# A change to a kernel

A Trainium2 kernel in Tile. Each change is traced through the code before it is run; then its result is given, and at the end why.

## The inputs

From the reference program:

~~~python
D_MODEL = 1024
BATCH = 1
SEQ = 512
DEPTH = 1
CHUNK = 64
N_META = 16
PAD_FRONT = CHUNK - N_META
SSD_EXPAND = 2
SSD_INNER = SSD_EXPAND * D_MODEL
SSD_HEAD_DIM = 64
SSD_HEADS = SSD_INNER // SSD_HEAD_DIM
SSD_GROUPS = 8
SSD_HPG = SSD_HEADS // SSD_GROUPS
SSD_STATE = 128
SSD_CONV = 4
SSD_GN = SSD_GROUPS * SSD_STATE
SSD_XBC = SSD_INNER + 2 * SSD_GN
POOL_WIDTH = D_MODEL
POOL_WINDOWS = (2, 4, 8, 16)
POOL_GROUPS = len(POOL_WINDOWS)
POOL_GROUP_DIM = POOL_WIDTH // POOL_GROUPS
N_BRANCH = 2
COL_Z = 0
COL_XBC = COL_Z + SSD_INNER
COL_DT = COL_XBC + SSD_XBC
COL_POOL = COL_DT + SSD_HEADS
COL_GATE = COL_POOL + POOL_WIDTH
IN_COLS = COL_GATE + N_BRANCH * D_MODEL
N_EXPERTS = 16
N_EXPERT_GROUPS = 4
EXPERTS_PER_GROUP = N_EXPERTS // N_EXPERT_GROUPS
TOP_K = 2
D_EXPERT = 512
DN_ALPHA = (2.0 * DEPTH) ** 0.25
DN_BETA = (8.0 * DEPTH) ** -0.25
LN_EPS = 1e-5
RMS_EPS = 1e-5
kernel_name = "hybrid_ssd_pool_moe_deepnorm"
~~~

The reference program's inputs, by name, type and shape:

~~~text
x: float32 [1, 512, 1024]
meta_tokens: float32 [16, 1024]
ln_in_g: float32 [1024]
ln_in_b: float32 [1024]
w_router: float32 [1024, 16]
w_in: float32 [1, 1024, 9248]
conv_w: float32 [1, 4, 4096]
conv_b: float32 [1, 4096]
dt_bias: float32 [1, 32]
a_log: float32 [1, 32]
d_skip: float32 [1, 32]
ssd_norm_w: float32 [1, 2048]
w_ssd_out: float32 [1, 2048, 1024]
w_pool: float32 [1, 4, 256, 256]
pool_scale: float32 [1, 1024]
b_gate: float32 [1, 2048]
w_out: float32 [1, 1024, 1024]
ln1_g: float32 [1, 1024]
ln1_b: float32 [1, 1024]
w_exp_gate: float32 [1, 16, 1024, 512]
w_exp_up: float32 [1, 16, 1024, 512]
w_exp_down: float32 [1, 16, 512, 1024]
ln2_g: float32 [1, 1024]
ln2_b: float32 [1, 1024]
~~~

## The kernel

This version passes the check below. Parts that the changes do not touch are left out, as marked.

~~~python
import itertools
import math
from contextlib import ExitStack
import concourse.bass as bass
import concourse.tile as tile
from concourse import mybir
from concourse._compat import with_exitstack
from concourse.masks import make_identity
F32 = mybir.dt.float32
F32R = mybir.dt.float32r
BF = mybir.dt.bfloat16
I32 = mybir.dt.int32
U32 = mybir.dt.uint32
AF = mybir.ActivationFunctionType
OP = mybir.AluOpType
AX = mybir.AxisListType
ENG = mybir.EngineType
D = 1024
NM = 16
S = 512
# ... lines 21 to 33 left out
NE = 16
DE = 512
ALPHA = 2.0 ** 0.25
LN_EPS = 1e-5
EPS2 = LN_EPS / ALPHA ** 2
RMS_EPS = 1e-5
NT = S // 128
NX = 10
CAP = 96
# ... lines 43 to 68 left out
SG = 1
EV = (0, 3, 2)
NPRE = 4
FAR = 65536
SEED = float(0x5F3759DF) - 2.0 ** 22 - 2.0 ** 31
class InOrder:
    def __init__(self, tc, eng):
        self.tc, self.eng = tc, eng
    def __getattr__(self, name):
        f = getattr(self.eng, name)
        return lambda *a, **k: self.tc.keep_in_program_order(f(*a, **k))
@with_exitstack
def hybrid_kernel(ctx, tc, x, meta_tokens, ln_in_g, ln_in_b, w_router, w_in, conv_w, conv_b,
# ... lines 82 to 84 left out
    V, A, G, T, Q = nc.vector, nc.scalar, nc.gpsimd, nc.tensor, nc.sync
# ... lines 86 to 90 left out
    def bcast_row(v, n):
        return bass.AP(tensor=v.tensor, offset=v.offset, ap=[[0, 128], [1, n]])
    consts = ctx.enter_context(tc.tile_pool(name="consts", bufs=1))
    dram = ctx.enter_context(tc.tile_pool(name="dram", bufs=1, space=bass.MemoryType.DRAM))
    rawp = ctx.enter_context(tc.tile_pool(name="raw", bufs=RP))
    ga = ctx.enter_context(tc.tile_pool(name="ga", bufs=1))
# ... lines 97 to 100 left out
    h1_dram = dram.tile([S, D], F32, name="h1_dram")
    s_dram = dram.tile([4, 128, 2, S], F32, name="s_dram")
    o_dram = dram.tile([S, D], F32, name="o_dram")
# ... lines 104 to 107 left out
    G.affine_select(out=mask, in_=mask, pattern=[[1, 128]], compare_op=OP.is_ge, fill=0.0,
                    base=0, channel_multiplier=-1)
# ... lines 110 to 114 left out
    G.affine_select(out=tri, in_=onesb, pattern=[[1, 128]], compare_op=OP.is_ge, fill=0.0,
                    base=-1, channel_multiplier=-1)
    exact = dict(allow_small_or_imprecise_dtypes=True)
    iota_r = consts.tile([128, 128], F32, name="iota_r")
    G.iota(iota_r, pattern=[[1, 128]], base=0, channel_multiplier=0, **exact)
    tokc = consts.tile([128, NT], F32, name="tokc")
    G.iota(tokc, pattern=[[128, NT]], base=-FAR, channel_multiplier=1, **exact)
    tokf = consts.tile([128, NT], F32, name="tokf")
    G.iota(tokf, pattern=[[128, NT]], base=0, channel_multiplier=1, **exact)
    rev4 = consts.tile([128, 4], F32, name="rev4")
    G.iota(rev4, pattern=[[-1, 4]], base=4, channel_multiplier=0, **exact)
    ohs = consts.tile([128, NT, NE], BF, name="ohs")
# ... lines 127 to 131 left out
    jc, epsc, epsq, ixl = (few[:, i:i + 1] for i in range(4))
# ... lines 133 to 139 left out
    wsl = consts.tile([128, NE], F32, name="wsl")
    ixq = [consts.tile([128, NE], I32, name=f"ixq{i}") for i in range(2)]
    wq = [consts.tile([128, NE], F32, name=f"wq{i}") for i in range(2)]
    rest = consts.tile([128, NT], I32, name="rest")
# ... lines 144 to 154 left out
    def rsqrt_steps(r, u, hv, src, scale, eps):
        yield V.tensor_scalar(hv, src, 0.5 * scale, 0.5 * eps, op0=OP.mult, op1=OP.add)
        yield V.tensor_scalar(r.bitcast(I32), hv.bitcast(I32), -0.5, SEED, op0=OP.mult, op1=OP.add)
        for _ in range(3):
            if r.shape[1] == 1:
                yield V.tensor_scalar(u, r, r, hv, op0=OP.mult, op1=OP.mult)
            else:
                yield V.tensor_mul(u, r, r)
                yield V.tensor_mul(u, u, hv)
            if r.shape[1] == 1:
                yield V.tensor_scalar(r, u, -1.5, r, op0=OP.add, op1=OP.mult)
            else:
                yield V.scalar_tensor_tensor(r, u, -1.5, r, op0=OP.add, op1=OP.mult)
    def run(steps):
        for _ in steps:
            pass
    def weave(*steps):
        steps = list(steps)
        while steps:
            steps = [s_ for s_ in steps if next(s_, None) is not None]
    def ln_stats(pool, v, rows=128, e=LN_EPS):
        st = pool.tile([128, 2, 6], F32, name="st", tag="st", bufs=2)
# ... lines 177 to 179 left out
    def ln_scale(pool, st, rows=128, e=LN_EPS, between=None):
        mv = pool.tile([128, 8], F32, name="mv", tag="mv", bufs=2)
        mean, var, r, u, nb, hv = (mv[:rows, i:i + 1] for i in range(6))
# ... lines 183 to 189 left out
    wsp = ctx.enter_context(tc.tile_pool(name="wsp", bufs=3, side="right"))
# ... lines 191 to 203 left out
    def split(src, n=1, E=None, copies=None):
# ... lines 205 to 207 left out
    def split_to(wh, wl, src, n=1, E=None, copies=None):
# ... lines 209 to 220 left out
    def gather(dst, src, ix):
        n = ix.shape[0]
        return G.indirect_dma_start(out=dst[:n], out_offset=None, in_=src, in_offset=off(ix), **lim(src))
    with ExitStack() as p1:
# ... lines 225 to 246 left out
            t = rawp.tile([128, KT, n], F32, name="raw", tag="raw")
# ... lines 248 to 285 left out
        st, yst, yend = {}, {}, {}
# ... lines 287 to 297 left out
            r = rawp.tile([128, KT, 256], F32, name="raw", tag="raw")
# ... lines 299 to 322 left out
        hd = hd_s.enter_context(tc.tile_pool(name="head", bufs=1, side="right"))
# ... lines 324 to 339 left out
        def rows(v, r0, n):
# ... lines 341 to 354 left out
        last_ = {}
        def evac_h(dst, src, k, n):
# ... lines 357 to 363 left out
            E = G if k % 4 < EV[1] else V
# ... lines 365 to 370 left out
        def stats(v, n, o):
            s_ = hd.tile([128, 2, 6], F32, name="st", tag="st", bufs=3)
            for h in range(2):
                V.bn_stats(s_[:n, h, :], v[:n, h * 512:(h + 1) * 512])
            V.bn_aggr(o[:n], s_[:n])
        def chain(i, scale):
            yield from rsqrt_steps(rq[i][:, 0], rq[i][:, 1], rq[i][:, 2], ab[i][:, :, 1], scale, LN_EPS)
        def norm(v, n, i, c):
            V.tensor_scalar(v[:n], v[:n], ab[i][:n, c, 0:1], rq[i][:n, 0, c:c + 1],
                            op0=OP.subtract, op1=OP.mult)
        plain = V, A, G
        V, A, G = (InOrder(tc, e_) for e_ in plain)
        wdr = rawp.tile([128, KT, 4, HEADS], F32, name="raw", tag="raw")
# ... lines 384 to 395 left out
        for t in (2, 3):
            a_ = ab[1][:, t - 2, :]
            nm = sums_[:, t - 2:t - 1]
# ... lines 399 to 424 left out
        for t in (2, 3):
            nm, r, nb = sums_[:, t - 2:t - 1], rq[1][:, 0, t - 2:t - 1], rq[1][:, 3, t - 2:t - 1]
# ... lines 427 to 438 left out
        V, A, G = plain
# ... lines 440 to 449 left out
        for ins in last_.values():
# ... lines 451 to 462 left out
        V.tensor_scalar(du, de, 1.0, None, op0=OP.add)
# ... lines 464 to 466 left out
        V.tensor_scalar(dq, dd, 0.0, None, op0=OP.is_equal)
# ... lines 468 to 472 left out
        V.scalar_tensor_tensor(dv, dv, 0.0, du, op0=OP.max, op1=OP.add)
# ... lines 474 to 476 left out
        V.tensor_scalar(de, dv, acol, None, op0=OP.mult)
# ... lines 478 to 482 left out
        for c0, n in chunks:
            A.activation(dq[:, c0:c0 + n], du[:, c0:c0 + n], AF.Exp, scale=-1.0,
                         bias=du[:, c0 + n - 1:c0 + n])
# ... lines 486 to 517 left out
        def g_pool(gi):
            MARK(f"pool{gi}")
            r = load_win(COL_POOL + gi * 256, 256) if gi else None
            rp = rawp.tile([128, 2, 256], F32, name="raw", tag="raw")
# ... lines 522 to 543 left out
            ze = ga.tile([128, 4, S], F32, name="ze")
            sg = [ze[:, j, :] for j in range(2)]
# ... lines 546 to 558 left out
        for ins in last_.values():
# ... lines 560 to 564 left out
        wr = rawp.tile([128, 3, KT, NE], F32, name="raw", tag="raw")
# ... lines 566 to 582 left out
        def ssd_a(g):
# ... lines 584 to 589 left out
            ze = ga.tile([128, 4, S], F32, name="ze")
# ... lines 591 to 620 left out
            XP = ga.tile([128, 2, NT, 256], F32, name="XP")
# ... lines 622 to 652 left out
            st[g].append((M, ze, X, prev))
        def ssd_b(g):
            MARK(f"ssdb{g}")
            xs, Bt, Ct, (M, ze, X, prev) = st.pop(g)
            zs, ea = ze[:, :2, :], ze[:, 2:, :]
            ys = []
            for j in range(2):
                dg = ss()
                of = ss()
                for c in range(NT):
                    T.matmul(of[:, c * 128:(c + 1) * 128], lhsT=prev[:, c, j * 128:(j + 1) * 128],
# ... lines 664 to 670 left out
                V.tensor_mul(y, of, ea[:, j, :])
                V.scalar_tensor_tensor(y, xs[j][:, NM:], col(C_DS + 2 * g + j), y,
                                       op0=OP.mult, op1=OP.add)
                V.tensor_add(y, y, dg)
                V.tensor_mul(y, y, zs[:, j, :])
                ys.append(y)
# ... lines 677 to 679 left out
            for j in range(2):
                A.activation(sq[j], ys[j], AF.Square)
                nw = col(C_NW + 2 * g + j)
                ends = [A.activation(yH[:, j, :], ys[j], AF.Copy, scale=nw).ins,
                        V.scalar_tensor_tensor(yL[:, j, :], ys[j], nw, yH[:, j, :],
                                               op0=OP.mult, op1=OP.subtract).ins]
            ends.append(V.tensor_add(sq[0], sq[0], sq[1]).ins)
# ... lines 687 to 693 left out
            run(rsqrt_steps(r, u, ve, pr[:, :NT], 1.0 / 256, RMS_EPS))
            yst[g] = (yH, yL, r)
        def g_out(g, wgt=None, ts=range(NT), ps2=()):
            MARK(f"out{g}")
            yH, yL, rstd = yst[g]
            wh, wl = wgt or out_w(g)
            for t, hf in [(t, hf) for t in ts for hf in range(2)]:
# ... lines 701 to 710 left out
                if (t, hf) in POOLED.get(g, ()):
                    f = pre[npre[0] % NPRE][:, :512]
                    npre[0] += 1
                    A.activation(f, ps, AF.Copy, scale=rstd[:, t:t + 1])
# ... lines 715 to 717 left out
                else:
                    last_[V] = V.scalar_tensor_tensor(a, ps, rstd[:, t:t + 1], a, op0=OP.mult, op1=OP.add).ins
        def out_w(g):
            r = rawp.tile([128, 2, D], F32, name="raw", tag="raw")
            Q.dma_start(r, w_ssd_out[0, g * 256:(g + 1) * 256, :].rearrange("(j p) c -> p j c", p=128))
# ... lines 723 to 725 left out
        for q in range(4):
            sg = gate_pair(q)
            gate(COL_GATE + q * 256, C_BG + 2 * q, [sg[:, j, :] for j in range(2)])
            Q.dma_start(s_dram[q], sg)
# ... lines 730 to 746 left out
        for q in range(4):
            sg = gate_pair(q)
            A.dma_start(sg, s_dram[q])
            sg0.append(sg)
# ... lines 751 to 754 left out
        def wo_half(hf):
            for u in range(2):
                r = rawp.tile([128, 4, 512], F32, name="raw", tag="raw")
                Q.dma_start(r, w_out[0, u * 512:(u + 1) * 512, hf * 512:(hf + 1) * 512]
                            .rearrange("(j p) c -> p j c", p=128))
                if hf:
                    with ExitStack() as late:
                        for ins in yend[GROUPS - 1]:
                            late.enter_context(tc.issue_after(ins))
                        wo[hf].append(wcols(split(r)))
                else:
                    if u:
                        w0 = hpool.tile([128, 4, 512], F32R, name="wo", tag="hL0")
                        w1 = [hpool.tile([128, 2, 512], F32R, name="wo", tag=f"hL{i}") for i in (1, 2)]
                        for i in range(2):
                            c = slice(2 * i, 2 * i + 2)
                            split_to(w0[:, c], w1[i], r[:, c], E=[G])
                        wo[hf].append(wcols([w0]) + [[t[:, k, :] for t in w1 for k in range(2)]])
                    else:
# ... lines 774 to 776 left out
                        wo[hf].append(wcols(w))
        wo_half(0)
        mixT = []
        def mix(t):
            MARK(f"mix{t}")
            c = slice(t * 128, (t + 1) * 128)
            mt = ga.tile([128, 2, KT, 128], F32R, name="mt", tag=("ze", "XP", "yHL", "M")[t])
            mixT.append(mt)
            for i in range(2):
                k4 = slice(4 * i, 4 * i + 4)
# ... lines 787 to 793 left out
                last_[A] = A.copy(mt[:, 0, k4], m).ins
                (G if (t, i) in MS else V).tensor_sub(mt[:, 1, k4], m, mt[:, 0, k4])
        def out_mm(t, hf, stages=None, at=()):
            pso = (ss() if PX == 2 else mm()[:, PX, :]) if (t, hf) == (0, 0) else psC.tile([128, 512], F32, name="pso")
            ops = [(k, w, i) for k in range(KT) for w, i in ((0, 0), (1, 0), (0, 1))]
            for n, (k, w, i) in enumerate(ops):
                for r in [r for m, r in at if m == n]:
                    next(stages[r])
                MARK(f"wo{t}{hf}")
# ... lines 803 to 816 left out
        lnp = p1.enter_context(tc.tile_pool(name="lnp", bufs=2, reuse_waits="tile"))
        vt = [lnp.tile([128, D], F32, name=f"v{t}", bufs=1) for t in range(NT)]
        g1B = lnp.tile([128, D], F32, name="g1B", bufs=1)
        b1B = lnp.tile([128, D], F32, name="b1B", bufs=1)
        rawx = [ctx.enter_context(tc.tile_pool(name=f"rawx{i}", bufs=1, side="right", reuse_waits="tile"))
                for i in range(RX)]
        wg, wu, wd = w_exp_gate[0], w_exp_up[0], w_exp_down[0]
        order = [g * 4 + k for k in range(4) for g in range(4)]
        first = rawx[RX - 1].tile([128, 4, 512], F32, name="raw", tag="raw")
        xT = hpool.tile([128, KT, 128], F32, name="xT", tag="hL1")
        xg1 = hpool.tile([128, D], F32, name="xg1", tag="hL2")
        hb = hpool.tile([128, 2, 2048], F32, name="hb", tag="hH")
        early = [hpool.tile([128, 4, 512], F32, name="rawh", tag="hL0"), hb[:, 0, :].rearrange("p (k c) -> p k c", k=4)]
        with tc.high_priority():
            G_ = InOrder(tc, G)
            for t in range(NT):
                G_.dma_start(vt[t], h_dram[t * 128:(t + 1) * 128, :])
            rows2(G_, first, wu[order[0]], 512)
            G_.dma_start(g1B, bcast_row(ln1_g, D))
            last_[G] = G_.dma_start(b1B, bcast_row(ln1_b, D)).ins
        with tc.issue_after(last_[G]):
            G.memset(xg1[:, 768:], 0.0)
            for i, pat in enumerate(([[32, 2], [0, 2], [1, 32]], [[0, 4], [1, 32]])):
                sel = xg1[:, 512 + 128 * i:640 + 128 * i]
                G.iota(sel, pattern=pat, base=64 * i, channel_multiplier=0, **exact)
                V.tensor_scalar(sel, sel, tokf[:, 0:1], None, op0=OP.is_equal)
        with tc.issue_after(last_[A]):
            A.activation(few[:, 6:7], epsc, AF.Exp)
        wg_ = [early[0], wsp.tile([128, 4, 512], F32, name="raww", tag="wh3", bufs=1)]
        wu_ = [early[1], first]
        for r, src, r0 in ((wg_[1], wg[order[0]], 512), (wg_[0], wg[order[0]], 0), (wu_[0], wu[order[0]], 0)):
            rows2(Q, r, src, r0)
        iw = ss()[:, :2 * NE]
        def small(name, n=1, dt=F32):
            return lnp.tile([128, n], dt, name=name, tag=name, bufs=1)
        sta = [lnp.tile([128, 2, 6], F32, name=f"sta{t}", bufs=1) for t in range(NT)]
        def post(t, hf, pso):
            c = slice(hf * 512, (hf + 1) * 512)
            V.scalar_tensor_tensor(vt[t][:, c], vt[t][:, c], ALPHA, pso, op0=OP.mult, op1=OP.add)
            V.bn_stats(sta[t][:, hf, :], vt[t][:, c])
        def rmax(o, i):
            V.tensor_reduce(out=o, in_=i, op=OP.max, axis=AX.X)
        def router(t):
            MARK(f"router{t}")
            v = vt[t]
            hT = lnp.tile([128, KT, 128], F32, name="hT", bufs=1)
            for i in range(2):
# ... lines 864 to 867 left out
                yield
                MARK(f"router{t}")
# ... lines 870 to 872 left out
            with tc.high_priority(offset=HP1) if t == NT - 1 else ExitStack():
                lg, mn = small("lg", NE), small("mn")
                mean, r, nb = ln_scale(lnp, sta[t], between=lambda mean: V.scalar_tensor_tensor(
                    lg, wsum, mean, pl[:, :NE], op0=OP.mult, op1=OP.subtract))
                V.scalar_tensor_tensor(lg, lg, r, wbias, op0=OP.mult, op1=OP.subtract)
                h1 = v
                V.tensor_reduce(out=mn, in_=lg, op=OP.min, axis=AX.X)
                e8 = small("e8", 32).rearrange("p (g c e) -> p g c e", g=4, c=2)
                ex = A.activation(e8, lg.rearrange("p (g e) -> p g e", g=4)[:, :, None, :].to_broadcast([128, 4, 2, 4]),
                             AF.Exp, scale=-1.0, bias=mn)
                exs.append(ex.ins)
                with tc.issue_after(ex.ins):
                    A.activation(v, v, AF.Identity, bias=nb, scale=r)
                if t < NT - 1:
                    G.dma_start(h1_dram[t * 128:(t + 1) * 128, :], h1)
                else:
                    with tc.issue_after(ex.ins):
                        A.dma_start(h1_dram[t * 128:(t + 1) * 128, :], h1)
                e4 = e8[:, :, 0, :]
                ef = e8.rearrange("p g c e -> p g (c e)")
                pr6 = small("pr6", 24).rearrange("p (g e) -> p g e", g=4)
                V.tensor_add(pr6[:, :, 0:4], ef[:, :, 0:4], ef[:, :, 1:5])
                V.tensor_add(pr6[:, :, 4:6], ef[:, :, 0:2], ef[:, :, 2:4])
                gs, gm, gq, gx = small("gs", 4), small("gm"), small("gq", 4), small("gx")
                rmax(gs, pr6)
                rmax(gm, pr6.rearrange("p g e -> p (g e)"))
                V.scalar_tensor_tensor(gq, gs, gm, rev4, op0=OP.is_equal, op1=OP.mult)
                rmax(gx, gq)
                ms = small("ms", NE)
                V.scalar_tensor_tensor(ms.rearrange("p (g e) -> p g e", g=4),
                                       rev4[:, :, None].to_broadcast([128, 4, 4]), gx, e4,
                                       op0=OP.is_equal, op1=OP.mult)
                m8, i8, fi = small("m8", 8), small("i8", 8, U32), small("fi", 2)
                V.max(out=m8, in_=ms)
                V.max_index(out=i8, in_max=m8, in_values=ms)
                V.tensor_copy(fi, i8[:, 0:2])
                oh = [oha[:, t, k, :] for k in range(2)]
                V.tensor_scalar(oh[0], iota_r[:, :NE], fi[:, 0:1], None, op0=OP.is_equal)
                V.scalar_tensor_tensor(ohs[:, t, :], iota_r[:, :NE], fi[:, 1:2], oh[0],
# ... lines 912 to 919 stand in the diff
            for q in range(t):
                T.matmul(pr[:, :NE], lhsT=onesb, rhs=ohs[:, q, :], start=(q == 0), stop=False)
            T.matmul(pr[:, :NE], lhsT=tri, rhs=ohs[:, t, :], start=(t == 0), stop=True)
            R0 = xg1[:, t * 128:(t + 1) * 128]
            e0 = slice(order[0], order[0] + 1)
            with tc.high_priority():
                r0_ins.append(V.scalar_tensor_tensor(R0, iota_r, pr[:, e0], ohs[:, t, e0].to_broadcast([128, 128]),
                                                     op0=OP.is_equal, op1=OP.mult).ins)
            R0s.append(R0)
            yield
            MARK(f"router{t}")
            with tc.high_priority(offset=HP2) if t >= NT - 2 else ExitStack():
                jk = small("jk", 2 * NE)
                den = small("den")
                V.tensor_add(den, m8[:, 0:1], m8[:, 1:2])
                V.reciprocal(den, den)
                V.tensor_scalar(wts[:, t, :], m8[:, 0:2], den, 1.0 / ALPHA, op0=OP.mult, op1=OP.mult)
                for k in range(2):
                    to = small(f"to{k}", 2 * NE)
                    A.activation(to[:, :NE], oh[k], AF.Copy, scale=tokc[:, t:t + 1])
                    A.activation(to[:, NE:], oh[k], AF.Copy, scale=wts[:, t, k:k + 1])
                    rk = rank[:, t, k:k + 1]
                    V.scalar_tensor_tensor(jk[:, k * NE:(k + 1) * NE], oh[k], 1.0, pr[:, :NE],
                                           op0=OP.mult, op1=OP.mult, accum_out=rk)
                    R = lnp.tile([128, 128], F32, name="R", tag=f"R{k}", bufs=1)
                    V.tensor_scalar(R, iota_r, rk, None, op0=OP.is_equal)
                    T.matmul(iw, lhsT=R, rhs=to, start=(t == 0 and k == 0), stop=(t == NT - 1 and k == 1))
            yield
        def x_out(ps, n):
            for k in range(KT):
                o, p = xT[:, k, :n], ps[k // 4][:, k % 4, :n]
                g, b = (gb1[:, i, k:k + 1] for i in range(2))
                if k < 4:
                    A.activation(o, p, AF.Identity, bias=b, scale=g)
                else:
                    last_[V] = V.tensor_scalar(o, p, g, b, op0=OP.mult, op1=OP.add).ins
        def place(t):
            MARK("place")
            if not xps:
                xps.extend(psC.tile([128, 4, 128], F32, name="pso") for _ in range(2))
            for k in range(KT):
                T.matmul(xps[k // 4][:, k % 4, :CAP], lhsT=cols2(vt[t], k), rhs=R0s[t][:, :CAP],
                         start=(t == 0 and k % 4 == 0), stop=(t == NT - 1 and k % 4 == 3))
        def quad(p, lhs, rhs, m, **kw):
            for j in range(4):
                last_['PE'] = T.matmul(p[BK * j:BK * (j + 1), m], lhsT=lhs(j), rhs=rhs(j), **kw).ins
        def gu(ws, ps=None):
            MARK("gu")
            if ps is None:
                ps = psG.tile([128, 256], F32, name="gu")
            for n in range(KT):
                w, k = ws[n // 4], n % 4
                quad(ps, lambda j: xT[:, n, BK * (j // 2):BK * (j // 2) + BK],
                     lambda j: w[:, k, 256 * (j % 2):256 * (j % 2) + 256], slice(0, 256),
                     start=(n == 0), stop=(n == KT - 1))
            return ps
# ... lines 976 to 980 left out
        T_, T = T, InOrder(tc, T)
        for hf in range(2):
            for t in range(1 - hf, NT):
                post(t, hf, out_mm(t, hf, stages, AT[t] if hf else ()))
        for r in LASTS:
            if isinstance(r, str):
                place(int(r))
            else:
                next(stages[r])
        with tc.high_priority():
            x_out(xps, CAP)
        pg0 = gu(wg_, psC.tile([128, 512], F32, name="pso")[:, :256])
        def to_idx(dst, src):
            return V.tensor_scalar(dst, src, float(FAR), None, op0=OP.add)
        MARK("idx")
        ix_ins = to_idx(idx, iw[:, :NE]).ins
        iws = small("iws", 2 * NE)
        V.tensor_copy(iws, iw)
        A.copy(wsl, iw[:, NE:])
        pq = ss()
        for i in range(2):
            sel = xg1[:, 512 + 128 * i:640 + 128 * i]
            T.matmul(pq[:, 2 * NE * i:2 * NE * (i + 1)], lhsT=sel, rhs=iws, start=True, stop=True)
            V.tensor_scalar(ixq[i], pq[:, 2 * NE * i:2 * NE * i + NE], 2.0 + 2.0 * i, few[:, 4 + i:5 + i],
                            op0=OP.mult, op1=OP.add)
            V.tensor_copy(wq[i], pq[:, 2 * NE * i + NE:2 * NE * (i + 1)])
        g1 = gather(xg1, h1_dram[:, :], idx[:CAP, order[1]:order[1] + 1]).ins
        pn = ss()
        for q in range(NT):
            T.matmul(pn[:, :NE], lhsT=onesb, rhs=ohs[:, q, :], start=(q == 0), stop=(q == NT - 1))
# ... lines 1011 to 1013 left out
        c1 = V.tensor_copy(ctab, cnt[0:1]).ins
        T = T_
        with tc.issue_after(c1), tc.issue_after(g1):
            for t in range(NT):
                V.tensor_mul(vt[t], vt[t], g1B)
                V.tensor_add(vt[t], vt[t], b1B)
                G.dma_start(o_dram[t * 128:(t + 1) * 128, :], vt[t])
    rawz = ctx.enter_context(tc.tile_pool(name="rawz", bufs=RZ, reuse_waits="tile"))
    mo = ctx.enter_context(tc.tile_pool(name="mo", bufs=2, reuse_waits="tile"))
    psG = ctx.enter_context(tc.tile_pool(name="psG", bufs=2, space=bass.MemoryType.PSUM, reuse_waits="tile"))
    psT = ctx.enter_context(tc.tile_pool(name="psT", bufs=3, space=bass.MemoryType.PSUM, reuse_waits="tile"))
# ... lines 1025 to 1029 left out
        return lambda shape, dt: pool.tile(list(shape), dt, name="raw", tag=tag, **kw)
    one, two = dict(bufs=1), dict(bufs=2)
    places = ([tile_of(wsp, "wl3", **one)] + [tile_of(rawp, "raw")] * RP
              + [tile_of(rawx[i], "raw") for i in range(RX - 2, -1, -1)]
              + [hb_(1)] + [tile_of(ga, t) for t in ("ze", "XP", "yHL", "M")]
              + [tile_of(wsp, t, **two) for t in ("wh", "wl")] * 2
              + [tile_of(hpool, "hL0"), tile_of(wsp, "wh3", **one), hb_(0), tile_of(rawx[RX - 1], "raw")]
              + [tile_of(rawz, "raw")] * RZ)
    def slot(shape, dt=F32):
        nu[0] += 1
        return places[(nu[0] - 1) % len(places)](shape, dt)
    def fetch(src, n):
        rs = []
        for u in range(2):
            r = slot((128, n // 128, src.shape[1]))
            if n == 512:
                rows2(Q, r, src, u * n)
            else:
                Q.dma_start(r, src[u * n:(u + 1) * n, :].rearrange("(k p) c -> p k c", p=128))
            rs.append(r)
        return rs
    YS = [mo.tile([128, 768], F32, name=f"ys{i}", bufs=1) for i in range(2)]
    hT = mo.tile([128, 4, 128], F32, name="hT", bufs=1)
    XG = [mo.tile([128, D], F32, name="xg", bufs=1), xg1]
    G.memset(XG[0], 0.0)
    def scatter(dst, src, ix, **kw):
        n = ix.shape[0]
        return G.indirect_dma_start(out=dst, out_offset=off(ix), in_=src[:n], in_offset=None, **lim(dst), **kw)
    def xprep(xg, n=CAP):
        MARK("xprep")
        ps = []
        for i in range(2):
            ps.append(psT.tile([128, 4, 128], F32, name="pt"))
            for k in range(4):
                T.transpose(ps[i][:, k, :n], cols2(xg[:n], 4 * i + k), ident[:n, :n])
        x_out(ps, n)
    gu3 = psG.tile([128, 256], F32, name="gu3", bufs=1)
    py3 = psY.tile([128, 256], F32, name="py3")
    def count(i):
        with tc.issue_after(last_['PE']):
            cnts[i] = nc.values_load(ctab[0:1, order[i]:order[i] + 1], engines=[ENG.PE], min_val=0, max_val=S)
    def third_block(i):
        if not i:
            return ExitStack()
        with ExitStack() as both:
            both.enter_context(tc.issue_after(last_["PE"]))
            both.enter_context(tc.If(cnts[i] > 2 * BK))
            return both.pop_all()
    def gu_third(i, ws):
        with third_block(i):
            for q, w2 in enumerate(ws):
                for n in range(KT):
                    w, k = w2[n // 4], n % 4
                    quad(gu3, lambda j: xT[:, n, 2 * BK:3 * BK], lambda j: w[:, k, 128 * j:128 * j + 128],
                         slice(128 * q, 128 * q + 128), start=(n == 0), stop=(n == KT - 1))
        return gu3
    def gu_all(src):
        ws = fetch(src, 512)
        ps = psG.tile([128, DE], F32, name="gu")
# ... lines 1089 to 1091 left out
    def silu(pg, n=256):
        MARK("act")
        sg = mo.tile([128, DE], F32, name="sg", bufs=SG)
        A.activation(sg[:, :n], pg[:, :n], AF.Silu)
        return sg
    def act(pg, pu, n=256, p3=None, sg=None):
        sg = sg or silu(pg, n)
        V.tensor_mul(sg[:, :n], sg[:, :n], pu[:, :n])
        if p3 is not None:
            A.activation(sg[:, 256:384], p3[:, :128], AF.Silu)
            V.tensor_mul(sg[:, 256:384], sg[:, 256:384], p3[:, 128:])
        return sg
    def htr(h, n=3):
        MARK("htr")
        p = psT.tile([128, 4, 128], F32, name="pt")
        for k in range(n):
            T.transpose(p[:, k, :], h[:, k * 128:(k + 1) * 128], ident)
        if n:
            A.copy(hT[:, :n], p[:, :n])
    def htr_split(h, hhl):
        MARK("htr")
# ... lines 1113 to 1124 left out
    def down(i, ws):
        MARK("down")
        p = psY.tile([128, 512], F32, name="py")
        for n in range(4):
            u, k = n // 2, n % 2
            w = ws[u]
            quad(p, lambda j: hT[:, k, 2 * BK * (j // 2) + BK * u:2 * BK * (j // 2) + BK * u + BK],
                 lambda j: w[:, k, 512 * (j % 2):512 * (j % 2) + 512], slice(0, 512), start=(n == 0), stop=(n == 3))
        with third_block(i):
            for n in range(4):
                w, k = ws[n // 2], n % 2
                quad(py3, lambda j: hT[:, 2, BK * n:BK * n + BK], lambda j: w[:, k, 256 * j:256 * j + 256],
                     slice(0, 256), start=(n == 0), stop=(n == 3))
        return p
    def down_all(src):
        ws = fetch(src, 256)
        p = [psG.tile([128, 512], F32, name="pye", tag="gu") for _ in range(2)]
# ... lines 1142 to 1146 left out
    def down_split(us, hhl):
        MARK("down")
        py = [psG.tile([128, 512], F32, name="pye", tag="gu")[:CAP] for _ in range(2)]
        for u in range(2):
# ... lines 1151 to 1154 left out
            for k, n, hf in ms:
                x_, ww = ((0, wh), (0, wl), (1, wh))[n]
                T.matmul(py[hf], lhsT=hhl[:, x_, 2 * u + k, :], rhs=ww[:, k, hf * 512:(hf + 1) * 512],
                         start=(u == 0 and k == 0 and n == 0), stop=(u == 1 and k == 1 and n == 2))
        return py
    def fl(v):
        return v.rearrange("p a b -> p (a b)")
    def apart(ins, n):
        for o in [o for a in adds[-n:] for o in a]:
            tc.declare_no_dep(ins, o, reason="experts of different groups have no token in common")
        if len(adds) > n:
            for o in adds[-n - 1]:
                tc.add_manual_dep(ins, o.name,
                                  mybir.DependencyInfo(mybir.DependencyClass.Sync, mybir.DependencyReason.DATA),
                                  reason="the last expert of the group")
    def add_rows(p, i):
        ys = YS[i % 2]
        both = []
        for q, (c, n) in enumerate(((slice(0, 512), 2), (slice(512, 768), 4))):
            A.activation(ys[:, c], (p, py3)[q], AF.Copy, scale=col_of(wq[q], i))
            sc = scatter(o_dram[:, :].rearrange("s (h c) -> (s h) c", h=n), ys[:, c], col_of(ixq[q], i),
                         compute_op=OP.add).ins
            apart(sc, 3)
            both.append(sc)
        tc.declare_no_dep(both[1], both[0], reason="different tokens")
        adds.append(both)
        return both
    gb2 = []
    def ln2_cols():
        mv = mo.tile([128, 8], F32, name="mv", tag="mv", bufs=5)
        return [mv[:, i:i + 1] for i in range(8)], mv[:, 0:2]
    def scale_steps(c, st=None, shift=False):
        mean, var, _, r, u, nb, hv, _ = c
        if st is not None:
            yield V.bn_aggr(st[1], st[0])
        yield from rsqrt_steps(r, u, hv, var, 1.0 if st else 1.0 / D, EPS2)
        if shift and st:
            yield V.scalar_tensor_tensor(nb, mean, -1.0, r, op0=OP.mult, op1=OP.mult)
        elif shift:
            yield V.tensor_mul(nb, mean, r)
    def ln2_apply(v, o, mean, r, c=slice(0, D)):
        V.scalar_tensor_tensor(o[:, c], v[:, c], mean, gb2[0][:, c], op0=OP.subtract, op1=OP.mult)
        V.scalar_tensor_tensor(o[:, c], o[:, c], r, gb2[1][:, c], op0=OP.mult, op1=OP.add)
    def gather_o(og, ix, E):
        E.memset(og, 0.0)
        gather(og, o_dram[:, :], ix)
        return og
    def add_part(py, w_, og, on, st, hf):
        c = slice(hf * 512, (hf + 1) * 512)
        V.scalar_tensor_tensor(on[:, hf, :], py[hf], w_, og[:, c], op0=OP.mult, op1=OP.add)
        V.bn_stats(st[:, hf, :], on[:, hf, :])
    def finish_rows(py, w_, ix, og):
        on, st = spare[0], bn_tile()
        for hf in range(2):
            add_part(py, w_, og, on, st, hf)
        scatter(o_dram[:, :], fl(on), ix)
        c, ag = ln2_cols()
        weave(scale_steps(c, (st, ag)))
        ln2_apply(fl(on), og, c[0], c[3])
# ... lines 1214 to 1299 stand in the diff
        efl = ov[:, 88:89 + NX]
        cmpt = ov[0:1, 104:104 + NX * NE].rearrange("p (j e) -> p j e", e=NE)
        V.tensor_scalar(ntx, cnt, float(CAP), None, op0=OP.is_gt)
        for lim in range(CAP + 128, S, 128):
            V.scalar_tensor_tensor(ntx, cnt, float(lim), ntx, op0=OP.is_gt, op1=OP.add)
        V.tensor_tensor_scan(inc, ones[:, :NE], ntx, 0.0, op0=OP.mult, op1=OP.add)
        V.tensor_sub(base, inc, ntx)
        for t in range(NT):
            for k in range(2):
                V.scalar_tensor_tensor(jk2, oha[:, t, k, :], 1.0, base, op0=OP.mult, op1=OP.mult,
                                       accum_out=bk[:, t, k:k + 1])
        V.scalar_tensor_tensor(sx, bk, 128.0, rank, op0=OP.mult, op1=OP.add)
        V.tensor_scalar(sx, sx, 1.0 - CAP, None, op0=OP.add)
        V.scalar_tensor_tensor(sx, rank, float(CAP), sx, op0=OP.is_ge, op1=OP.mult)
        V.tensor_scalar(sx, sx, -1.0, None, op0=OP.add)
        V.tensor_tensor(out=cmpt, in0=inc[0:1, None, :].to_broadcast([1, NX, NE]),
                        in1=iota_r[0:1, 0:NX, None].to_broadcast([1, NX, NE]), op=OP.is_le)
        V.tensor_reduce(out=efl[0:1, 1:1 + NX], in_=cmpt, op=OP.add, axis=AX.X)
        V.tensor_scalar(efl[0:1, 1:1 + NX], efl[0:1, 1:1 + NX], float(NE - 1), None, op0=OP.min)
        V.tensor_copy(efl[0:1, 0:1], inc[0:1, NE - 1:NE])
        V.tensor_copy(etab, efl[0:1, :])
    def col_of(v, i):
        return v[:, order[i]:order[i] + 1]
    def ix_of(i):
        return idx[:CAP, order[i]:order[i] + 1]
    adds = []
    overflow()
    plain = V, A, G, Q, T
    T = InOrder(tc, T)
# ... lines 1329 to 1335 stand in the diff
        pg = gu(wg2) if i else pg0
        if i:
            count(i)
            htr(hs.pop(i - 1))
        pu = gu(wu2)
        hs[i] = act(pg, pu, p3=gu_third(i, (wg2, wu2)))
# ... lines 1342 to 1385 stand in the diff
    nu[0] = after
    with tc.For_i(0, nx, 1) as j:
        ex = nc.values_load(etab[0:1, bass.ds(j + 1, 1)], engines=[ENG.SP], min_val=0, max_val=NE - 1)
        scatter(o_dram[:, :], fl(on), ixl[:CAP])
        V.memset(ixl, FAR)
        sr = mo.tile([128, NT, 2], F32, name="sr", bufs=1)
        V.tensor_scalar(sr, sx, jc, None, op0=OP.subtract)
        V.tensor_scalar(jc, jc, 128.0, None, op0=OP.add)
        pi = psT.tile([128, 512], F32, name="pt")
        for t in range(NT):
            for k in range(2):
                R = fl(spare[0])[:, 128 * k:128 * k + 128]
                V.tensor_scalar(R, iota_r, sr[:, t, k:k + 1], None, op0=OP.is_equal)
                tw = mo.tile([128, 2], F32, name="twx")
                V.tensor_copy(tw[:, 0:1], tokc[:, t:t + 1])
                V.tensor_copy(tw[:, 1:2], wts[:, t, k:k + 1])
                T.matmul(pi[:, 0:2], lhsT=R, rhs=tw, start=(t == 0 and k == 0), stop=(t == NT - 1 and k == 1))
        ixx = mo.tile([128, 1], I32, name="ixx", bufs=1)
        wx = mo.tile([128, 1], F32, name="wx", bufs=1)
        to_idx(ixx, pi[:, 0:1])
        V.tensor_copy(wx, pi[:, 1:2])
        V.memset(XG[0], 0.0)
        gather(XG[0], h1_dram[:, :], ixx)
        ox = gather_o(slot((128, 2, D))[:, 0, :], ixx, V)
        xprep(XG[0], 128)
        e1 = bass.ds(ex, 1)
        hx = act(gu_all(wg[e1].rearrange("o d f -> (o d) f")), gu_all(wu[e1].rearrange("o d f -> (o d) f")), DE)
        htr(hx, 4)
        p = down_all(wd[e1].rearrange("o d f -> (o d) f"))
        finish_rows(p, wx, ixx, ox)
DBG = lambda *a: None
MARK = lambda *a: None
_INS = ["x", "meta_tokens", "ln_in_g", "ln_in_b", "w_router", "w_in", "conv_w", "conv_b", "dt_bias",
        "a_log", "d_skip", "ssd_norm_w", "w_ssd_out", "w_pool", "pool_scale", "b_gate", "w_out",
        "ln1_g", "ln1_b", "w_exp_gate", "w_exp_up", "w_exp_down", "ln2_g", "ln2_b"]
_OUTS = [((1, S, D), "float32")]
def kernel(**inputs):
# ... lines 1423 to 1429 left out
    for name in _INS:
        a = _np.ascontiguousarray(inputs[name])
        arrays[f"in_{name}_dram"] = a
        args.append(nc.dram_tensor(f"in_{name}_dram", a.shape, _mybir.dt.from_np(a.dtype), kind="ExternalInput").ap())
    for i, (shape, dtype) in enumerate(_OUTS):
        dt = _mybir.dt.from_np(_np.dtype(dtype))
        args.append(nc.dram_tensor(f"out_{i}_dram", shape, dt, kind="ExternalOutput").ap())
# ... lines 1437 to 1440 left out
~~~

## The check

Each version is built for the chip and then run in the instruction-level simulator with its race detector on. The run must end, and the outputs must be finite and agree with the reference within bounds. A version can fail by a data race, a semaphore race, a deadlock, NaN or inf, wrong values, a read of memory that it has not written, or a refusal by the build. The simulator fills memory that was never written with NaN and refuses most reads of bytes that still belong to an earlier tile. Tile gives a tile its slot at its first write; tiles of one tag take their slots in the order in which the code first writes them, while other ready work may be reordered; a deadlock over slots is found when the kernel is built.

## Change 1, to the kernel above

~~~diff
--- before.py
+++ after.py
@@ -912,8 +912,11 @@
                                        op0=OP.is_equal, op1=OP.add)
                 V.tensor_scalar(oh[1], iota_r[:, :NE], fi[:, 1:2], None, op0=OP.is_equal)
             with tc.high_priority(offset=-3000):
-                V.scalar_tensor_tensor(rest[:, t:t + 1], ohs[:, t, NE - 1:NE], float(FAR), tokf[:, t:t + 1],
-                                       op0=OP.mult, op1=OP.add)
+                rf = tokf[:, t:t + 1]
+                for e_ in order[-3:]:
+                    o_ = rest[:, t:t + 1] if e_ == order[-1] else small("rf")
+                    V.scalar_tensor_tensor(o_, ohs[:, t, e_:e_ + 1], float(FAR), rf, op0=OP.mult, op1=OP.add)
+                    rf = o_
             yield
             MARK(f"router{t}")
             pr = ss()
@@ -1214,86 +1217,47 @@
         scatter(out, og, ix)
     def bn_tile():
         return mo.tile([128, 2, 6], F32, name="st", tag="st", bufs=3)
-    def finish(py, w_, ix, og, on, o):
-        MARK("fin")
-        junk = fl(spare[0])
-        mv = mo.tile([128, NT + 1, 2], F32, name="mvf", bufs=1)
-        rs = mo.tile([128, 4, NT + 1], F32, name="rsf", bufs=1)
-        st, st0 = bn_tile(), bn_tile()
-        def sums(t):
-            mean, var, nm = mv[:, t + 1, 0:1], mv[:, t + 1, 1:2], rs[:, 3, t + 1:t + 2]
-            A.activation(junk, o[t], AF.Copy, scale=1.0 / D, accum_out=mean)
-            yield A.activation(nm, mean, AF.Copy, scale=-D ** -0.5)
-            A.activation(junk, o[t], AF.Square, bias=nm, scale=D ** -0.5, accum_out=var)
-        PC = 1024
-        pieces = [slice(c, c + PC) for c in range(0, D, PC)]
-        def root(i):
-            A.activation(rs[:, 0, i:i + 1], mv[:, i, 1:2], AF.Sqrt, bias=epsc)
-        def scales(i, neg=False):
-            r, u, hv, nb = (rs[:, k, i:i + 1] for k in range(4))
-            yield V.tensor_scalar(hv, mv[:, i, 1:2], EPS2, -0.5, op0=OP.add, op1=OP.mult)
-            yield V.reciprocal(r, r)
-            yield V.tensor_scalar(u, r, r, hv, op0=OP.mult, op1=OP.mult)
-            yield V.tensor_scalar(r, u, 1.5, r, op0=OP.add, op1=OP.mult)
-            if neg:
-                yield V.tensor_scalar(nb, r, mv[:, i, 0:1], -1.0, op0=OP.mult, op1=OP.mult)
-        def norm(i, v, src=None):
-            for c in pieces:
-                yield V.tensor_scalar(v[:, c], (v if src is None else src)[:, c], mv[:, i, 0:1], rs[:, 0, i:i + 1],
-                                      op0=OP.subtract, op1=OP.mult)
-        def scaled(i, v):
-            A.activation(v, v, AF.Identity, bias=rs[:, 3, i:i + 1], scale=rs[:, 0, i:i + 1])
-        def gain(v, E):
-            for c in pieces:
-                yield E.tensor_mul(v[:, c], v[:, c], gb2[0][:, c])
-        def parts():
+    class Finish:
+        def __init__(self, rows, junk):
+            self.rows, self.junk, self.n = rows, junk, len(rows)
+            self.mv = mo.tile([128, self.n, 2], F32, name="mvf", bufs=1)
+            self.rs = mo.tile([128, 4, self.n], F32, name="rsf", bufs=1)
+            self.sts = []
+        def stats(self, i):
+            st = bn_tile()
             for hf in range(2):
-                c = slice(hf * 512, (hf + 1) * 512)
-                yield V.scalar_tensor_tensor(on[:CAP, hf, :], py[hf], w_, og[:CAP, c], op0=OP.mult, op1=OP.add)
-                yield V.bn_stats(st[:, hf, :], on[:, hf, :])
-        def stats(s_, v, i):
-            for hf in range(2):
-                yield V.bn_stats(s_[:, hf, :], v[:, hf * 512:(hf + 1) * 512])
-        def store(t):
-            return scatter(out, o[t], rest[:, t:t + 1], compute_op=OP.add).ins
-        for t in range(NT):
-            last_['SP'] = Q.dma_start(o[t], o_dram[t * 128:(t + 1) * 128, :]).ins
-        Q.dma_start(gb2[1], bcast_row(ln2_b, D))
-        st2 = bn_tile()
-        run(stats(st0, o[0], 1))
-        V.bn_aggr(mv[:, 1, :], st0)
-        root(1)
-        run(sums(1))
-        root(2)
-        c1 = scales(1, neg=True)
-        weave(parts(), c1, c1)
-        V.bn_aggr(mv[:, 0, :], st)
-        scaled(1, o[0])
-        root(0)
-        weave(stats(st2, o[2], 3), scales(0), scales(2, neg=True))
-        V.bn_aggr(mv[:, 3, :], st2)
-        s3 = sums(3)
-        next(s3)
-        root(3)
-        run(s3)
-        root(4)
-        scaled(2, o[1])
-        weave(itertools.chain(norm(0, og, fl(on)), gain(og, V)), scales(3, neg=True))
-        scaled(3, o[2])
-        run(gain(o[0], G))
-        sts = [scatter(out, og, ix, compute_op=OP.add).ins]
-        sts.append(store(0))
-        c4 = scales(4, neg=True)
-        weave(gain(o[1], V), c4, c4)
-        scaled(4, o[3])
-        sts.append(store(1))
-        run(gain(o[2], V))
-        sts.append(store(2))
-        run(gain(o[3], V))
-        sts.append(store(3))
-        for n, s_ in enumerate(sts):
-            for o_ in sts[:n]:
-                tc.declare_no_dep(s_, o_, reason="different rows")
+                V.bn_stats(st[:, hf, :], self.rows[i][:, hf * 512:(hf + 1) * 512])
+            V.bn_aggr(self.mv[:, i, :], st)
+        def sums(self, i):
+            mean, var, nm = self.mv[:, i, 0:1], self.mv[:, i, 1:2], self.rs[:, 3, i:i + 1]
+            A.activation(self.junk, self.rows[i], AF.Copy, scale=1.0 / D, accum_out=mean)
+            A.activation(nm, mean, AF.Copy, scale=-D ** -0.5)
+            A.activation(self.junk, self.rows[i], AF.Square, bias=nm, scale=D ** -0.5, accum_out=var)
+        def parts_of(self, c):
+            return self.mv[:, c, 0], self.mv[:, c, 1], *(self.rs[:, k, c] for k in range(4))
+        def scales(self, c):
+            mean, var, r, u, hv, nb = self.parts_of(c)
+            run(rsqrt_steps(r, u, hv, var, 1.0, EPS2))
+            V.scalar_tensor_tensor(nb, mean, -1.0, r, op0=OP.mult, op1=OP.mult)
+        def root(self, c):
+            A.activation(self.rs[:, 0, c], self.mv[:, c, 1], AF.Sqrt, bias=epsc)
+        def steps(self, c):
+            mean, var, r, u, hv, nb = self.parts_of(c)
+            V.tensor_scalar(hv, var, EPS2, -0.5, op0=OP.add, op1=OP.mult)
+            V.reciprocal(r, r)
+            V.tensor_mul(u, r, r)
+            V.tensor_mul(u, u, hv)
+            V.scalar_tensor_tensor(r, u, 1.5, r, op0=OP.add, op1=OP.mult)
+            V.scalar_tensor_tensor(nb, mean, -1.0, r, op0=OP.mult, op1=OP.mult)
+        def scaled(self, i):
+            v = self.rows[i]
+            A.activation(v, v, AF.Identity, bias=self.rs[:, 3, i:i + 1], scale=self.rs[:, 0, i:i + 1])
+        def gain(self, i):
+            V.tensor_mul(self.rows[i], self.rows[i], gb2[0])
+        def store(self, i, ix):
+            self.sts.append(scatter(out, self.rows[i], ix, compute_op=OP.add).ins)
+            for o_ in self.sts[:-1]:
+                tc.declare_no_dep(self.sts[-1], o_, reason="different rows")
     def overflow():
         _, ntx, inc, base, jk2 = (ov[:, n * NE:(n + 1) * NE] for n in range(5))
         bk = ov[:, 80:88].rearrange("p (t k) -> p t k", k=2)
@@ -1329,7 +1293,7 @@
     cnts = {}
     hs = {}
     last = NE - 1
-    for i, e in enumerate(order[:last]):
+    for i, e in enumerate(order[:last - 1]):
         if i:
             gather(XG[(i + 1) % 2], h1_dram[:, :], ix_of(i + 1))
         wg2, wu2 = (fetch(wg[e], 512), fetch(wu[e], 512)) if i else (wg_, wu_)
@@ -1342,44 +1306,96 @@
         xprep(XG[(i + 1) % 2])
         if i:
             add_rows(down(i - 1, fetch(wd[order[i - 1]], 256)), i - 1)
-    e = order[last]
-    wg_, wp_ = fetch(wg[e], 512), fetch(wd[order[last - 1]], 256)
-    wu_, wd_ = fetch(wu[e], 512), fetch(wd[e], 256)
+    i, e = last - 1, order[last - 1]
+    wg2, wu2, w3 = fetch(wg[e], 512), fetch(wu[e], 512), fetch(wd[order[last - 2]], 256)
+    wg_, wp_ = fetch(wg[order[last]], 512), fetch(wd[e], 256)
+    wu_, wd_ = fetch(wu[order[last]], 512), fetch(wd[order[last]], 256)
     r = slot((128, 2, D))
     gb2 += [r[:, 0, :], r[:, 1, :]]
-    fv = [slot((128, 2, D)) for _ in range(3)]
-    fv = [v[:, j, :] for v in fv for j in range(2)]
+    Q.dma_start(gb2[0], bcast_row(ln2_g, D))
+    fv = [slot((128, 2, D)) for _ in range(4)]
+    fv = [v[:, k, :] for v in fv for k in range(2)]
+    for t in range(NT):
+        Q.dma_start(fv[t], o_dram[t * 128:(t + 1) * 128, :])
+    rows3 = fv[NT:NT + 3]
+    for v in rows3:
+        G.memset(v, 0.0)
+    gather(XG[(i + 1) % 2], h1_dram[:, :], ix_of(i + 1))
+    pg = gu(wg2)
+    count(i)
+    htr(hs.pop(i - 1))
+    pu = gu(wu2)
+    V, A, G = (InOrder(tc, e_) for e_ in (V, A, G))
+    hs[i] = act(pg, pu, p3=gu_third(i, (wg2, wu2)))
+    xprep(XG[(i + 1) % 2])
     us = [[slot((128, 2, D), F32R) for _ in range(2)] for _ in range(2)]
     hhl = slot((128, 4, 512), F32R).rearrange("p a c -> p (a c)")[:, :768]
     hhl = hhl.rearrange("p (h k c) -> p h k c", h=2, k=4)
     spare = slot((128, 4, 512))
-    spare = [spare[:, 2 * j:2 * j + 2] for j in range(2)]
+    spare = [spare[:, 2 * k:2 * k + 2] for k in range(2)]
     after = nu[0]
-    og = fv[NT]
-    G.memset(og, 0.0)
-    G.memset(fl(spare[1])[CAP:], 0.0)
-    go = gather(og, o_dram[:, :], ix_of(last)).ins
-    apart(go, 2)
-    pg = gu(wg_)
-    count(last)
-    V, A = (InOrder(tc, e_) for e_ in (V, A))
-    htr(hs.pop(last - 1))
-    sg = silu(pg)
-    for sc in add_rows(down(last - 1, wp_), last - 1):
-        tc.declare_no_dep(sc, go, reason="experts of different groups have no token in common")
-    with tc.issue_after(sc):
-        G.dma_start(gb2[0], bcast_row(ln2_g, D))
+    on = spare[1]
+    V.memset(fl(on)[CAP:], 0.0)
     for w, (wh, wl) in zip(wd_, us):
         A.copy(wh, w)
         V.tensor_sub(wl, w, wh)
+    add_rows(down(i - 1, w3), i - 1)
+    def rows_of(k, ins, n):
+        ins.append(gather(rows3[k], o_dram[:, :], ix_of(last - 2 + k)).ins)
+        return ins[-1]
+    gets = []
+    apart(rows_of(2, gets, 2), 2)
+    rows_of(0, gets, 0)
+    fin = Finish(fv[:NT] + rows3[:2] + [fl(on)], fl(spare[0]))
+    tiles = slice(0, NT)
+    for t in range(NT):
+        fin.stats(t)
+    fin.scales(tiles)
+    pg = gu(wg_)
+    count(last)
+    htr(hs.pop(i))
+    sg = silu(pg)
+    for sc in add_rows(down(i, wp_), i):
+        for g_ in gets:
+            tc.declare_no_dep(sc, g_, reason="experts of different groups have no token in common")
+    for t in range(NT - 1):
+        fin.scaled(t)
+        fin.gain(t)
+    for t in range(2):
+        fin.store(t, rest[:, t:t + 1])
+    rows_of(1, gets, 0)
     act(None, gu(wu_), p3=gu_third(last, (wg_, wu_)), sg=sg)
     htr_split(sg, hhl)
     A.activation(epsq, epsc, AF.Sqrt)
     py = down_split(us, hhl)
-    G, Q = (InOrder(tc, e_) for e_ in (G, Q))
-    on = spare[1]
-    finish(py, col_of(wsl, last)[:CAP], ix_of(last), og, on, fv[:NT])
+    fin.scaled(NT - 1)
+    fin.gain(NT - 1)
+    for t in range(2, NT):
+        fin.store(t, rest[:, t:t + 1])
+    fin.sums(NT)
+    fin.stats(NT + 1)
+    two, end = slice(NT, NT + 2), slice(NT + 2, NT + 3)
+    w_, og, st = col_of(wsl, last)[:CAP], rows3[2], bn_tile()
+    fin.root(two)
+    add_part(py, w_, og[:CAP], on[:CAP], st[:CAP], 0)
+    fin.steps(two)
+    add_part(py, w_, og[:CAP], on[:CAP], st[:CAP], 1)
+    fin.scaled(NT)
+    V.bn_aggr(fin.mv[:CAP, NT + 2, :], st[:CAP])
+    fin.root(end)
+    fin.gain(NT)
+    fin.store(NT, ix_of(last - 2))
+    fin.steps(end)
+    fin.scaled(NT + 1)
+    fin.gain(NT + 1)
+    fin.store(NT + 1, ix_of(last - 1))
+    A.activation(og, fl(on), AF.Identity, bias=fin.rs[:, 3, NT + 2:NT + 3], scale=fin.rs[:, 0, NT + 2:NT + 3])
+    fin.rows[NT + 2] = og
+    fin.gain(NT + 2)
+    fin.store(NT + 2, ix_of(last))
     V, A, G, Q, T = plain
+    with tc.issue_after(fin.sts[-1]):
+        last_['SP'] = Q.dma_start(gb2[1], bcast_row(ln2_b, D)).ins
     V.tensor_copy(ixl[:CAP], ix_of(last))
     with tc.issue_after(last_['SP']):
         nx = nc.values_load(etab[0:1, 0:1], min_val=0, max_val=NX)
~~~

### Trace

1. The hunks in order.
 - Router: the one write of `rest[:, t:t + 1]` becomes a loop over `order[-3:]`, with a new tile `small("rf")` (pool `lnp`, tag "rf", F32 [128, 1]).
 - `finish` is replaced by class `Finish`, with `mvf` [128, n, 2], `rsf` [128, 4, n] and the shared `st` tiles.
 - The expert loop stops at `order[:last - 1]`, so its last trip is i = 13.
 - The tail handles experts 14 and 15 of the order by hand. Slots for `fv` go from 3 to 4, rows are gathered into `rows3`, stores are split into seven, and `gb2[1]` is loaded after the last store.

2. The order of experts. `order = [g * 4 + k for k in range(4) for g in range(4)]` is 0, 4, 8, 12, 1, 5, 9, 13, 2, 6, 10, 14, 3, 7, 11, 15. So `order[-3:]` is [7, 11, 15] and `order[-1]` is 15. Those experts belong to groups 1, 2 and 3. The router masks all scores outside one group through `gx`, so a token holds at most one of the three. The sum for `rest` is then tokf + FAR or tokf. The arithmetic is right and still exact in fp32 (65536 + 511).

3. The loop by hand, t = 0. `rf = tokf[:, 0:1]`.
 - Trip e_ = 7: 7 is not 15, so `o_ = small("rf")` makes tile A. The instruction reads `ohs[:, 0, 7:8]` and `tokf`, and writes A. A takes its slot here.
 - Trip e_ = 11: 11 is not 15, so `o_ = small("rf")` makes tile B. The instruction reads `ohs[:, 0, 11:12]` and `rf`, which is A, and writes B.
 - Trip e_ = 15: `o_ = rest[:, 0:1]`; it reads B.
 So two tiles of tag "rf" are made per t, and the middle instruction touches both.

4. How many slots has tag "rf"? `small` is `return lnp.tile([128, n], dt, name=name, tag=name, bufs=1)`. The name is the tag and `bufs=1` overrides the pool's 2. There is one slot, and A and B share it.

5. Can B get that slot at its first write? A's slot is freed by a release that depends on all of A's accessors. A's last accessor is the e_ = 11 instruction, since it reads `rf`. That same instruction is B's first write, which needs the slot. So the instruction needs A released, and A's release needs the instruction. Would the low priority of `tc.high_priority(offset=-3000)` matter? It shifts when the instruction is considered, not what it needs. Does any other "rf" slot exist under another pool or tag? No other line shown names that tag. `reuse_waits="tile"` on `lnp` could alter what a new tile waits for, but not that it needs an old tile's bytes to be over with; nothing shown lets one instruction read the old tile and own the new one in a single slot. The cycle is there at t = 0, before any other tile of the tag.

6. Compare neighbours that reuse one-slot tags. `lg`, `mn`, `jk`, `den` and `to{k}` are made once per t, and each next tile is first written by an instruction that does not read the previous one of its tag; those are freed once the earlier tile's accessors are done. `tensor_reduce` into `gx` reads `gq`, a different tag. In-place updates such as `V.scalar_tensor_tensor(lg, lg, r, ...)` use one tile object, not two. Only "rf" reads its own predecessor in the write.

7. The tail's expert indices. The loop's trip i = 13 gathers 14 into `XG[0]` and adds 12. The tail has i = 14, gathers 15 into `XG[1]` (`xg1`), uses `htr(hs.pop(13))`, adds 13 from `w3` = fetch of `order[13]`, later pops 14 and adds it with `wp_`. Order and weights agree.

8. The early reads of `o_dram`. `fv[t]` is loaded when adds 0 to 12 have been written in the code; rows that adds 13, 14 and 15 touch are those of experts 7, 11 and 15, which `rest` drops past FAR. `rows_of(2)` for expert 15 calls `apart(..., 2)` after add 13, so it is freed from 12 and 13 (groups 0 and 1) and given a dependency on add 11 (expert 14, group 3). `rows_of(0)` for expert 7 keeps all dependencies, add 13 included. `rows_of(1)` comes after add 14. The `declare_no_dep` of add 14 (expert 11, group 2) against gathers of experts 7 and 15 holds by disjoint tokens.

9. Are unwritten rows read? `rows3` tiles are zeroed by `G.memset(v, 0.0)` before the gathers. `fl(on)[CAP:]` is zeroed by `V.memset`, and `add_part` writes rows below CAP. For the last group, `bn_aggr` writes `fin.mv[:CAP, NT + 2, :]` only, while `root(end)` reads `self.mv[:, c, 1]` over 128 partitions. Rows 96 to 127 of column 6 of `mvf` have no writer in the printed lines. The tile is new with `bufs=1`, so that read would be of memory never written or of another tile's bytes: a second fault in simulation, unless the elided text covers it, and nothing printed does. `fin.steps(end)` reads those rows as well.

10. A check of step 9. Did the removed code have the same full-row read of `mv[:, 0, :]`? It ran `V.bn_aggr(mv[:, 0, :], st)` over all 128 partitions, with stats over `on[:, hf, :]`, whose rows from CAP were zeroed. The new line narrows both to CAP, so the gap is new.

11. The remaining places. `gb2[1]` is read only in `finish_rows`, within the overflow loop, and its load is tracked by Tile, so moving it late leaves no unordered read. In-place `scaled` on `og` reads `fl(on)` and writes `og` after `add_part` has used `og`. Stores are freed from each other with disjoint rows. The new Vector operands are SBUF, apart from `py` in PSUM as the only PSUM tensor, so they are legal.

12. Weighing. Step 5 is met when the build schedules slots: a one-slot tag whose second tile is first written by the instruction that reads the first. It holds on every schedule, at the first router tile. Step 9 would come only at a run, in the tail, so it ranks after. The forecast is a deadlock over the "rf" slot, found while the kernel is built.

Verdict before the run: it deadlocks (chance of passing: 3 in 100).

### Result

The version deadlocked.

~~~text
DeadlockException: Deadlock detected!
Tile raw_7459 (needed by I-7460, InstDMACopy from kernel.py::1051) is waiting for a slot of tag 'raw' (without tag= or offset=, a tile's tag is its name) of pool 'raw' (bufs=2); all of that tag's slots are held by raw_6607, raw_6609.
Tile raw_7457 (needed by I-7458, InstDMACopy from kernel.py::1051) is waiting for a slot of tag 'wl3' of pool 'wsp' (bufs=1); all of that tag's slots are held by raw_6605.
Tile raw_7508 (needed by I-7509, InstDMACopy from kernel.py::195) is waiting for a slot of tag 'raw' (without tag= or offset=, a tile's tag is its name) of pool 'rawx3' (bufs=1); all of that tag's slots are held by raw_6611.
Tile raw_7510 (needed by I-7511, InstDMACopy from kernel.py::195) is waiting for a slot of tag 'raw' (without tag= or offset=, a tile's tag is its name) of pool 'rawx2' (bufs=1); all of that tag's slots are held by raw_6782.
Tile raw_7512 (needed by I-7513, InstDMACopy from kernel.py::195) is waiting for a slot of tag 'raw' (without tag= or offset=, a tile's tag is its name) of pool 'rawx1' (bufs=1); all of that tag's slots are held by raw_6784.
Tile raw_7683 (needed by I-7684, InstDMACopy from kernel.py::1051) is waiting for a slot of tag 'raw' (without tag= or offset=, a tile's tag is its name) of pool 'rawx0' (bufs=1); all of that tag's slots are held by raw_6830.
Tile raw_7731 (needed by I-7732, InstDMACopy from kernel.py::195) is waiting for a slot of tag 'ze' of pool 'ga' (bufs=1); all of that tag's slots are held by raw_6833.
Tile raw_7733 (needed by I-7734, InstDMACopy from kernel.py::195) is waiting for a slot of tag 'XP' of pool 'ga' (bufs=1); all of that tag's slots are held by raw_6835.
Tile rf_5955 (needed by I-5956, InstTensorScalarPtr from kernel.py::918) is waiting for a slot of tag 'rf' (without tag= or offset=, a tile's tag is its name) of pool 'lnp' (bufs=1); all of that tag's slots are held by rf_5953.
[cut]
~~~

## Trying a fix

Steps 4 and 5 found it: `rf_5955` is the second tile, needed by I-5956 at line 918, and `rf_5953` is the first, holding the only slot of `lnp` (bufs=1). A repair updates one tile in place. Step 9's unwritten rows of `mvf` are filled too.

~~~diff
--- before.py
+++ after.py
@@ -914,6 +914,7 @@
             with tc.high_priority(offset=-3000):
                 rf = tokf[:, t:t + 1]
+                rt = small("rf")
                 for e_ in order[-3:]:
-                    o_ = rest[:, t:t + 1] if e_ == order[-1] else small("rf")
+                    o_ = rest[:, t:t + 1] if e_ == order[-1] else rt
                     V.scalar_tensor_tensor(o_, ohs[:, t, e_:e_ + 1], float(FAR), rf, op0=OP.mult, op1=OP.add)
                     rf = o_
@@ -1348,4 +1349,5 @@
     rows_of(0, gets, 0)
     fin = Finish(fv[:NT] + rows3[:2] + [fl(on)], fl(spare[0]))
+    V.memset(fin.mv[CAP:, NT + 2, :], 0.0)
     tiles = slice(0, NT)
     for t in range(NT):
~~~

Each token tile now makes one `rf` tile, updated in place as `lg` is, so no first write reads its predecessor and no space is added. The memset gives rows 96 to 127 a finite variance of zero before `root(end)`. The other waits in the cut message probably follow from the stuck router, since the tail's slots recount without a cycle. A hidden fault in the long new tail remains the main risk. Chance of passing: 66 in 100.

The patched version passed the check.

The run confirms that the deadlock is gone and that the long tail passes the check; the patched version was not run on a chip. The patch cures the fault and gives up nothing of the change. The memset was never tested alone, so it is not proven to be needed. "holding the only slot of `lnp`" is too wide: it is the one slot of tag "rf". "the tail's slots recount without a cycle" rests on a recount that is not shown, and the value of `RZ`, which it needs, is left out.

## Why change 1 failed

A tile's release depends on all its accessors, so with one slot per tag no instruction may both read one tile and be the first writer of the next. The rule comes from Tile's slot and release rules together with `tag=name, bufs=1` in `small`. Before the change nothing had to be handed over: each t had a single instruction, which wrote straight into `rest[:, t:t + 1]` from `tokf`, with no tile in between.

On a chip. The build stops while the instructions are being ordered, so no program exists and nothing reaches a chip.

The trace in hindsight. The forecast of the trace was right. Step 5 decided it: "A's release needs the instruction", after step 4 had counted one slot and step 3 two tiles per t. One side step is false: step 11 says "In-place `scaled` on `og`", but the line is `A.activation(og, fl(on), ...)`, a separate call that is not in place, and `fin.rows[NT + 2]` becomes `og` only afterwards. The result settles the slot question alone. The second suspicion, in steps 9 and 10, was never reached in the failing version, whose build stopped first; the patched version does not have it, since a memset writes those rows before `root(end)` reads them.

To carry over. When a change allocates tiles of one tag inside a chained loop, count the slots: with `bufs=1`, an instruction that first writes the next tile while reading the previous one can never get its slot, whereas updating one tile in place can.
